# A change to a kernel

A Trainium2 kernel in raw Bass. Each change is traced through the code before it is run; then its result is given, and at the end why.

## The inputs

From the reference program:

~~~python
D_MODEL = 1024
BATCH = 1
SEQ = 256
DEPTH = 2
EPS = 1e-6
HEAD_DIM = 64
ROPE_THETA = 10000.0
BLOCK = 128
SWA_HEADS = 8
SWA_KV_HEADS = 2
SWA_WINDOW = BLOCK
DSA_HEADS = 8
DSA_KV_HEADS = 2
IDX_HEADS = 4
IDX_DIM = 64
DSA_TOPK = 256
RET_HEADS = 4
RET_KEY_DIM = 64
RET_VAL_DIM = 128
RET_CHUNK = 128
POOL_WINDOWS = (2, 4, 8, 16)
POOL_GROUP_DIM = 128
N_BRANCH = 4
BRANCH_WIDTH = 512
MEM_LEN = 256
X_HEADS = 4
X_HEAD_DIM = D_MODEL // X_HEADS
D_FF = (7 * D_MODEL) // 2
N_EXPERTS = 8
TOP_K = 2
IN_SIZES = (
    SWA_HEADS * HEAD_DIM, SWA_KV_HEADS * HEAD_DIM, SWA_KV_HEADS * HEAD_DIM,
    DSA_HEADS * HEAD_DIM, DSA_KV_HEADS * HEAD_DIM, DSA_KV_HEADS * HEAD_DIM,
    IDX_HEADS * IDX_DIM, IDX_DIM, IDX_HEADS,
    RET_HEADS * RET_KEY_DIM, RET_HEADS * RET_KEY_DIM, RET_HEADS * RET_VAL_DIM, RET_HEADS * RET_VAL_DIM,
    len(POOL_WINDOWS) * POOL_GROUP_DIM,
    N_BRANCH * D_MODEL,
)
D_IN = sum(IN_SIZES)
kernel_name = "hybrid_gated_parallel_mixer_block"
def setup_inputs(seed: int = 0) -> dict:
    key = jax.random.key(seed)
    ks = jax.random.split(key, 24)
    f32 = jnp.float32
    n_dense = (DEPTH + 1) // 2
    n_moe = DEPTH // 2
    n_pool = len(POOL_WINDOWS)
    xw = X_HEADS * X_HEAD_DIM
    def dense(k, shape, fan_in):
        return jax.random.normal(k, shape, f32) * (fan_in ** -0.5)
    def gain(k, shape, scale=0.02):
        return 1.0 + scale * jax.random.normal(k, shape, f32)
    return {
        "x": jax.random.normal(ks[0], (BATCH, SEQ, D_MODEL), f32),
        "mem": jax.random.normal(ks[1], (BATCH, MEM_LEN, D_MODEL), f32),
        "positions": jnp.arange(SEQ, dtype=jnp.int32)[None, :]
        + jax.random.randint(ks[2], (BATCH, 1), 0, 1024, dtype=jnp.int32),
        "norm_mix": gain(ks[3], (DEPTH, D_MODEL)),
        "w_in": dense(ks[4], (DEPTH, D_MODEL, D_IN), D_MODEL),
        "attn_sink": 0.5 * jax.random.normal(ks[5], (DEPTH, SWA_HEADS), f32),
        "w_branch": dense(ks[6], (DEPTH, N_BRANCH, BRANCH_WIDTH, D_MODEL), BRANCH_WIDTH),
        "w_out": dense(ks[7], (DEPTH, D_MODEL, D_MODEL), D_MODEL),
        "pool_w": dense(ks[8], (DEPTH, n_pool, POOL_GROUP_DIM, POOL_GROUP_DIM), POOL_GROUP_DIM),
        "pool_scale": gain(ks[9], (DEPTH, n_pool * POOL_GROUP_DIM), 0.1),
        "norm_cross": gain(ks[10], (DEPTH, D_MODEL)),
        "norm_mem": gain(ks[11], (DEPTH, D_MODEL)),
        "w_xq": dense(ks[12], (DEPTH, D_MODEL, xw), D_MODEL),
        "w_xkv": dense(ks[13], (DEPTH, D_MODEL, 2 * xw), D_MODEL),
        "w_xo": dense(ks[14], (DEPTH, xw, D_MODEL), xw),
        "norm_ffn": gain(ks[15], (DEPTH, D_MODEL)),
        "dense_w_gu": dense(ks[16], (n_dense, D_MODEL, 2 * D_FF), D_MODEL),
        "dense_w_down": dense(ks[17], (n_dense, D_FF, D_MODEL), D_FF),
        "router_w": dense(ks[18], (n_moe, D_MODEL, N_EXPERTS), D_MODEL),
        "moe_w_gu": dense(ks[19], (n_moe, N_EXPERTS, D_MODEL, 2 * D_FF), D_MODEL),
        "moe_w_down": dense(ks[20], (n_moe, N_EXPERTS, D_FF, D_MODEL), D_FF),
        "norm_final": gain(ks[21], (D_MODEL,)),
    }
def setup_inputs(seed=0):
    import zlib
    import numpy as np
    out = dict(_drawn_inputs(seed))
    spreads = {}
    factors = {'attn_sink': 4.372, 'norm_cross': 2.667, 'norm_final': 2.747}
    for name, (base, spread) in spreads.items():
        noise = np.random.default_rng([zlib.crc32(name.encode()), seed]).standard_normal(out[name].shape)
        drawn = base * np.exp(spread * noise) if base else spread * noise
        out[name] = __import__('jax').numpy.asarray(drawn.astype(out[name].dtype))
    for name, factor in factors.items():
        out[name] = (out[name] * factor).astype(out[name].dtype)
    return out
~~~

## The kernel

This version passes the check below. Parts that the changes do not touch are left out, as marked.

~~~python
import math
from contextlib import ExitStack
import numpy as np
import concourse.bass as bass
from concourse import mybir
F32 = mybir.dt.float32
F32R = mybir.dt.float32r
I32 = mybir.dt.int32
U32 = mybir.dt.uint32
ALU = mybir.AluOpType
ACT = mybir.ActivationFunctionType
AX = mybir.AxisListType
P = 128
# ... lines 14 to 57 left out
        elif c.name not in ("idx", "xo1"):
# ... lines 59 to 69 left out
        self.sem, self.steps = sem, list(steps)
    def at(self, turn, step):
        return turn * len(self.steps) + (self.steps.index(step) + 1)
# ... lines 73 to 97 left out
def build(nc, x_in, mem_in, positions, norm_mix, w_in, attn_sink, w_branch, w_out, pool_w, pool_scale,
          norm_cross, norm_mem, w_xq, w_xkv, w_xo, norm_ffn, dense_w_gu, dense_w_down, router_w,
          moe_w_gu, moe_w_down, norm_final, out):
    DEPTH, D = norm_mix.shape
    T = x_in.shape[1]
    NT = T // P
# ... lines 104 to 122 left out
    with ctx:
# ... lines 124 to 129 left out
        def sem(name):
            return ctx.enter_context(nc.semaphore(name))
        x = sb("x", [P, NT, D])
        tok, tok_low = sb_shared("tok", [P, NT, D], "tok_low", [P, NT * D])
        memT, expert_lo0 = sb_shared("memT", [P, KD, T], "expert_lo0", [P, 4 * UNIT])
        stat0 = sb("stat0", [P, 2, 8, T], F32R)
        stat1 = sb("stat1", [P, 2, 8, T], F32R)
# ... lines 137 to 167 left out
        ones, triu, slots_iota = pool_m1[:, 0, :], pool_m1[:, 1, :], pool_m1[:, 2, :]
# ... lines 169 to 226 left out
        slot_of = sb("slot_of", [P, NT, 8])
# ... lines 228 to 247 left out
        bank = [ctx.enter_context(nc.psum_tensor(f"bank{i}", [P, 512], F32)) for i in range(8)]
# ... lines 249 to 294 left out
        mem_split = Signal(sem("mem_split"), ["low", "high"])
# ... lines 296 to 337 left out
        got_landed = sem("got_landed")
        y_stored = sem("y_stored")
        back_landed = sem("back_landed")
        back_added = sem("back_added")
# ... lines 342 to 347 stand in the diff
        first_rows = sem("first_rows")
        route_dve = sem("route_dve")
        route_act = sem("route_act")
# ... lines 351 to 432 left out
        def gain_at(layer, kind, k):
            col = ("mix", "cross", "mem", "ffn").index(kind) * 16 + layer * 8 + k
            return gains[:, col:col + 1]
# ... lines 436 to 451 left out
        def f32_of(ap):
            return ap.bitcast(F32)
        @block.sync
        def _(sp):
# ... lines 456 to 513 left out
            for o in range(len(JOB)):
                load_expert(0, o, job_base(0), o < SLOTS)
                if o == STORE_AT:
                    sp.wait_ge(tokens_act, 1)
                    sp.dma_start(h_rows.rearrange("(t p) d -> p t d", p=P), tok[:, :, :]).then_inc(rows_stored, 16)
# ... lines 519 to 537 left out
            sp.dma_start(out[0, 0:P, :], tok[:, 0, :]).then_inc(stored, 16)
            for half in range(2):
                cols = slice(half * 512, (half + 1) * 512)
                sp.wait_ge(final_rows, 2 + half)
                sp.dma_start(out[0, P:T, cols], tok[:, 1, cols]).then_inc(stored, 16)
            sp.wait_ge(stored, 16 * 3)
        @block.gpsimd
        def _(gp):
            made = [0]
            def step(ins):
                made[0] += 1
                ins.then_inc(const_step, 1)
# ... lines 550 to 600 left out
            def added(layer, name, t, out, a, b):
                gp.tensor_tensor(out, a, b, ALU.add).then_inc(rope_add.sem, 1)
# ... lines 603 to 641 left out
            with gp.Fori(1, n_jobs) as j:
                gp.wait_ge(gather_full.sem, gather_full.at(j - 1, "high"))
# ... lines 644 to 650 left out
            for t in range(NT):
# ... lines 652 to 656 left out
                for c in range(2):
                    gp.tensor_tensor(x[:, t, :], x[:, t, :], tok[:, c, :], ALU.add).then_inc(back_added, 1)
                    gp.wait_ge(back_added, 2 * t + c + 1)
        @block.scalar
        def _(act):
            def hi(b, width=UNIT):
                act.wait_ge(raw_landed[slot(b)], landed_at(b))
                act.wait_ge(block_used, number(b) + 1)
                act.activation(w_hi[:, slot(b), :, 0:width], raw[:, slot(b), :, 0:width], ACT.Copy).then_inc(hi_done, 1)
            def expert_hi_of(b):
                act.wait_ge(raw_landed[slot(b)], landed_at(b))
                act.wait_ge(block_used, number(b) + 1)
                act.activation(expert_hi(b), expert_raw(b), ACT.Copy).then_inc(hi_done, 1)
# ... lines 670 to 685 left out
            def root_of_mean(own, other, turn, step):
                act.wait_ge(other.sem, other.at(turn, step))
                act.activation(rt[:, :], ss[:, :], ACT.Sqrt, bias=eps_sb[:, 0:1], scale=1.0 / D).then_inc(own.sem, 1)
# ... lines 689 to 691 left out
            def split_gain(layer, name, dst, kind, q):
                act.wait_ge(small_full.sem, full_at(layer, name))
                for i, k in enumerate((2 * q, 2 * q + 1)):
                    ins = act.activation(dst[:, 0, k, :], small(layer, name)[:, i * T:(i + 1) * T], ACT.Copy,
                                         scale=gain_at(layer, kind, k))
                ins.then_inc(act_hi.sem, 1)
            def split_pool(layer, i):
                act.wait_ge(small_full.sem, full_at(layer, f"pooly{i}"))
                for j in range(2):
                    g = 2 * i + j
                    ins = act.activation(stat1[:, 0, g, :], small(layer, f"pooly{i}")[:, j * T:(j + 1) * T], ACT.Copy,
                                         scale=gains[:, 64 + 4 * layer + g:65 + 4 * layer + g])
                ins.then_inc(act_hi.sem, 1)
            def split_rows(layer, name, dst, t):
                act.wait_ge(small_full.sem, full_at(layer, name))
                act.activation(dst[:, :, t * P:(t + 1) * P],
                                         small(layer, name)[:, :].rearrange("p (k n) -> p k n", k=4), ACT.Copy).then_inc(act_hi.sem, 1)
            def split_branch(layer, letter, k0, user):
                act.wait_ge(bank_sem(layer, f"o_{letter.lower()}1"), emptied_at(layer, f"o_{letter.lower()}1"))
                act.wait_ge(block_used, chunk_at(layer, user))
                for t in range(NT):
                    act.activation(stat1[:, 0, k0:k0 + 4, t * P:(t + 1) * P], branch_of(letter, t), ACT.Copy).then_inc(act_hi.sem, 1)
            def split_pair(layer, name, dst, q):
                act.wait_ge(small_full.sem, full_at(layer, name))
                act.activation(dst[:, 0, 2 * q:2 * q + 2, :],
                                         small(layer, name)[:, :].rearrange("p (k n) -> p k n", k=2), ACT.Copy).then_inc(act_hi.sem, 1)
# ... lines 718 to 721 left out
            def copy_small(layer, name, dst, n):
                act.wait_ge(small_full.sem, full_at(layer, name))
                src = small(layer, name)[:, 0:n * P].rearrange("p (k n) -> p k n", k=n)
                act.activation(dst, src, ACT.Copy).then_inc(bank_sem(layer, name), 1)
            def evac(layer, c, dst, rs, func=ACT.Copy):
                act.wait_ge(block_used, chunk_at(layer, c.name))
                act.activation(dst[:, 0], acc(c, 0)[:, :], func, scale=rs[:, 0:1])
                act.activation(dst[:, 1], acc(c, 1)[:, :], func, scale=rs[:, 1:2]).then_inc(acc_free[c.parity].sem, 1)
            def exps(layer, g):
# ... lines 731 to 733 left out
                for h in range(8):
                    ins = act.activation(scores[:, h, 0:nk], scores[:, h, 0:nk], ACT.Exp, bias=snm[:, h:h + 1],
                                         scale=0.125, accum_out=ssum[:, h:h + 1])
# ... lines 737 to 740 left out
            def relu(layer, name, lo, nk):
                act.wait_ge(small_full.sem, full_at(layer, name))
                (act.activation(relu_sb[:, lo:4:2, 0:nk],
                                       small(layer, name)[:, 0:2 * nk].rearrange("p (h n) -> p h n", h=2), ACT.Relu,
                                       scale=0.125)).then_inc(bank_sem(layer, name), 1)
# ... lines 746 to 762 left out
            def retention_sums(layer):
# ... lines 764 to 770 left out
                act.activation(rrt[:, :, :], rss[:, :, :], ACT.Sqrt, bias=eps_sb[:, 0:1], scale=1.0 / P).then_inc(ret_act.sem, 1)
# ... lines 772 to 779 left out
            def split_small(layer, name, dst):
                act.wait_ge(small_full.sem, full_at(layer, name))
                act.activation(dst, small(layer, name)[:, :].rearrange("p (k n) -> p k n", k=dst.shape[1]), ACT.Copy).then_inc(act_hi.sem, 1)
# ... lines 783 to 795 left out
            def first_layer_extras(name, i):
                if (name, i) == ("kv", 0):
                    for q in range(4):
                        act.wait_ge(small_full.sem, full_at(0, f"w{q}"))
                        act.activation(memT[:, 2 * q:2 * q + 2, :], small(0, f"w{q}")[:, :].rearrange("p (k n) -> p k n", k=2),
                                       ACT.Copy).then_inc(bank_sem(0, f"w{q}"), 1)
                    act.wait_ge(consts_ready, 3)
                    for h in range(4):
                        lg = float(np.log1p(-np.float32(2.0 ** (-5.0 - h))))
                        act.activation(decay[:, h, :], sel_mask[:, 0:T].bitcast(I32), ACT.Exp, scale=lg).then_inc(trig_step, 1)
                elif (name, i) == ("pu", 1):
                    act.wait_ge(trig_dve, TRIG_REDUCED)
                    act.activation(sin1[:, :, :], red, ACT.Sin).then_inc(trig_step, 1)
                    act.activation(nsin1[:, :, :], red, ACT.Sin, scale=-1.0).then_inc(trig_step, 1)
# ... lines 810 to 818 left out
            def work(layer, name, i):
# ... lines 820 to 829 left out
                elif at == ("idx", 1):
                    if layer == 0:
                        act.wait_ge(trig_step, TRIG_SINES)
                    for j in range(2):
                        act.wait_ge(small_full.sem, full_at(layer, f"pool{j}"))
                        (act.activation(pooled_t[:, 2 * j:2 * j + 2, :],
                                               small(layer, f"pool{j}")[:, :].rearrange("p (g n) -> p g n", g=2), ACT.Copy)).then_inc(bank_sem(layer, f"pool{j}"), 1)
# ... lines 837 to 959 left out
            def router_rows(name, q):
                act.wait_ge(small_full.sem, full_at(1, name))
                for i, k in enumerate((2 * q, 2 * q + 1)):
                    ins = act.activation(feed_t[:, k, :], small(1, name)[:, i * T:(i + 1) * T], ACT.Copy,
                                         scale=gain_at(1, "ffn", k))
                ins.then_inc(bank_sem(1, name), 1)
            def dense_work(which, u, i):
# ... lines 967 to 970 left out
                if which == "g" and i == 1:
                    if u == 0:
                        act.wait_ge(norm_dve.sem, norm_dve.at(0, "ffn inv"))
# ... lines 974 to 983 left out
                if (which, u, i) == ("d", UNITS - 1, 1):
                    split_gain(1, "h0", stat0, "mix", 0)
                    split_gain(1, "h1", stat0, "mix", 1)
            def hidden_turned(u, first):
                act.wait_ge(dense_tr.sem, dense_tr.at(u, "tr"))
                for t in range(NT):
                    src = bank[first + t][:, :].rearrange("p (k n) -> p k n", k=4)
                    ins = act.activation(hidden_t(0, u)[:, :, t * P:(t + 1) * P], src, ACT.Copy)
                ins.then_inc(dense_hi.sem, 1)
            def expert_work(j, o, first, last):
                which, v, i = JOB[o]
                turn = j * XUNITS + v
                if which == "g" and last_piece(v, i):
                    act.wait_ge(block_used, used_at((job_base(j), o)))
                    if v or not first:
# ... lines 999 to 1004 left out
                elif first and (which, v, i) == ("d", 1, 1):
                    act.wait_ge(tables_full, 1)
                    act.activation(last_pick_t, bank[4][:, P:P + T].rearrange("p (t n) -> p t n", t=NT), ACT.Copy).then_inc(last_pick_turned, 1)
                elif (which, v, i) == ("d", XUNITS - 2, 1):
                    expert_turned(turn + 1, v + 1)
                elif (which, v, i) == ("d", XUNITS - 1, 0) and not last:
                    gathered(j + 1, 0)
                elif (which, v, i) == ("d", XUNITS - 1, 1):
                    if not last:
                        gathered(j + 1, 1)
                    act.wait_ge(y_first_full.sem, y_first_full.at(j, "y"))
                    act.wait_ge(gate_ready.sem, gate_ready.at(j, "gate"))
                    if not first:
                        act.wait_ge(y_stored, j * 16)
                    act.activation(y_sb[:, 0:512], bank[6][:, :], ACT.Copy, scale=gate_now[:, 0:1]).then_inc(y_first_copied.sem, 1)
                    act.wait_ge(block_used, used_at((job_base(j), o)))
                    act.activation(y_sb[:, 512:1024], bank[7][:, :], ACT.Copy, scale=gate_now[:, 0:1]).then_inc(y_copied.sem, 1)
            def expert_turned(turn, v):
                act.wait_ge(ffn_tr.sem, ffn_tr.at(turn, "tr"))
                for h in range(XW[v] // 512):
                    ins = act.activation(expert_hid_t(0, v)[:, 4 * h:4 * h + 4, :],
                                         bank[4 + h][:, :].rearrange("p (k n) -> p k n", k=4), ACT.Copy)
                ins.then_inc(ffn_hi.sem, 1)
            def gathered(j, i):
                act.wait_ge(gather_full.sem, gather_full.at(j, ("low", "high")[i]))
                for k in range(4):
# ... lines 1031 to 1036 stand in the diff
                    if first and JOB[o] == ("g", 0, 1):
                        act.wait_ge(route_dve, ROUTE_DIFF)
                        act.activation(rt_exp, rt_diff, ACT.Exp).then_inc(route_act, 1)
                    if not last or o + LEAD < len(JOB):
                        expert_hi_of((job_base(j), o + LEAD))
            def first_block_hi(kt):
                if kt % 2 == 0:
                    act.wait_ge(raw_landed[0] if kt else first_landed, 16)
                act.wait_ge(block_used, 1)
                act.activation(w_hi[:, 0, kt, :], raw[:, 0, kt, :], ACT.Copy).then_inc(hi_done if kt == 3 else first_hi, 1)
# ... lines 1047 to 1051 left out
            act.activation(rrt[:, 0, 0:1], eps_sb[:, :], ACT.Copy)
            act.wait_ge(setup_free, 1)
            split_gain(0, "h0", stat0, "mix", 0)
            first_block_hi(0)
            first_block_hi(1)
            split_gain(0, "h1", stat0, "mix", 1)
# ... lines 1058 to 1060 left out
            split_gain(0, "h2", stat0, "mix", 2)
            split_gain(0, "h3", stat0, "mix", 3)
# ... lines 1063 to 1075 left out
                    for n, step in enumerate(DENSE):
                        dense_work(*step)
                        hi_planned(MIX_BLOCKS + n + LEAD)
            act.wait_ge(norm_dve.sem, norm_dve.at(1, "ffn inv"))
# ... lines 1080 to 1087 stand in the diff
            with act.Fori(1, n_jobs - 1) as j:
                expert_job(j, False)
            expert_job(n_jobs - 1, False, True)
            act.activation(rrt[:, 0, 0:1], eps_sb[:, :], ACT.Sqrt)
            act.wait_ge(scatter_added, 2)
            act.activation(tok[:, 0, :], x[:, 0, :], ACT.Square, accum_out=ss[:, 0:1]).then_inc(ends_act.sem, 1)
            act.wait_ge(ends_act.sem, ends_act.at(0, "sq0"))
            act.activation(rt[:, 0:1], ss[:, 0:1], ACT.Sqrt, bias=eps_sb[:, 0:1], scale=1.0 / D).then_inc(ends_act.sem, 1)
            act.wait_ge(scatter_added, 3)
            act.activation(tok[:, 1, 0:512], x[:, 1, 0:512], ACT.Square, accum_out=ss[:, 1:2]).then_inc(ends_act.sem, 1)
            act.wait_ge(ends_act.sem, ends_act.at(0, "sq1"))
            act.wait_ge(ends_dve.sem, ends_dve.at(0, "rest"))
            act.activation(rt[:, 1:2], ss[:, 1:2], ACT.Sqrt, bias=rrs[:, 0, 0:1], scale=1.0 / D).then_inc(ends_act.sem, 1)
        @block.vector
        def _(dve):
            def lo(b, width=UNIT):
                dve.wait_ge(hi_done, number(b) + 1)
                dve.tensor_tensor(in_place_lo(b)[:, :, 0:width], raw[:, slot(b), :, 0:width],
                                  f32_of(w_hi[:, slot(b), :, 0:width]), ALU.subtract).then_inc(lo_done, 1)
# ... lines 1107 to 1114 left out
            def expert_lo(b):
                dve.wait_ge(hi_done, number(b) + 1)
                dve.wait_ge(block_used, number(b) + (1 + SLOTS - EXPERT_LO))
                dve.tensor_tensor(expert_low(b), expert_raw(b), f32_of(expert_hi(b)), ALU.subtract).then_inc(lo_done, 1)
# ... lines 1119 to 1168 left out
            def split_rows(layer, name, k0, t):
                dve.wait_ge(act_hi.sem, act_hi.at(layer, name))
                cols = slice(t * P, (t + 1) * P)
                (dve.tensor_tensor(stat1[:, 1, k0:k0 + 4, cols],
                                          small(layer, name)[:, :].rearrange("p (k n) -> p k n", k=4),
                                          f32_of(stat1[:, 0, k0:k0 + 4, cols]), ALU.subtract)).then_inc(bank_sem(layer, name), 1)
# ... lines 1175 to 1181 left out
            def split_pair(layer, name, dst, q):
                dve.wait_ge(act_hi.sem, act_hi.at(layer, name))
                (dve.tensor_tensor(dst[:, 1, 2 * q:2 * q + 2, :],
                                          small(layer, name)[:, :].rearrange("p (k n) -> p k n", k=2),
                                          f32_of(dst[:, 0, 2 * q:2 * q + 2, :]), ALU.subtract)).then_inc(bank_sem(layer, name), 1)
# ... lines 1187 to 1193 left out
            def rotate(layer, name):
# ... lines 1195 to 1199 left out
                for t in range(NT):
                    if n:
                        dve.wait_ge(rope_add.sem, rope_add.at(layer, f"{ROPE_CHUNKS[n - 1]}{t}"))
                    src, scale = acc(c, t), rs_mix[:, t:t + 1]
# ... lines 1204 to 1226 left out
            def rank_weighed(layer, t):
# ... lines 1228 to 1239 left out
                dve.tensor_tensor(w, w, mask_c[:, T - nk:T], ALU.add).then_inc(rank.sem, 1)
# ... lines 1241 to 1249 left out
            def rank_masked(layer, t):
# ... lines 1251 to 1257 left out
                dve.tensor_tensor(m, m, mask_c[:, T - nk:T], ALU.add).then_inc(rank.sem, 1)
            def soft_start(layer, g):
# ... lines 1260 to 1272 left out
                for i in range(banks):
# ... lines 1274 to 1276 left out
                    (dve.tensor_tensor(scores[:, h:h + hn, 0:nk],
                                              small(layer, name)[:, :].rearrange("p (h n) -> p h n", h=hn),
                                              mask.rearrange("p (a n) -> p a n", a=1).broadcast_to([P, hn, nk]),
                                              ALU.add)).then_inc(bank_sem(layer, name), 1)
# ... lines 1281 to 1284 left out
                if g[0] == "a":
# ... lines 1286 to 1291 left out
                    dve.tensor_tensor(sds[:, :], sink_sb[:, layer, :], sm[:, :], ALU.subtract).then_inc(sig.sem, 1)
                else:
                    dve.tensor_scalar(snm[:, :], smx[:, :], -0.125, None, ALU.mult).then_inc(sig.sem, 1)
            def soft_end(layer, g):
                sig = soft_dve[g]
                if g[0] == "a":
                    dve.wait_ge(soft_act[g].sem, soft_act[g].at(layer, "sink exp"))
                    dve.tensor_tensor(ssum[:, :], ssum[:, :], ses[:, :], ALU.add).then_inc(sig.sem, 1)
# ... lines 1300 to 1334 left out
            def gated(layer, name):
# ... lines 1336 to 1344 left out
                if branch != "D":
                    dve.tensor_tensor(merged[:, :, cols], merged[:, :, cols], gate[:, :, :], ALU.add).then_inc(up_added.sem, 1)
# ... lines 1347 to 1377 left out
            def split_small(layer, name, low, high):
                dve.wait_ge(act_hi.sem, act_hi.at(layer, name))
                dve.tensor_tensor(low, small(layer, name)[:, :].rearrange("p (k n) -> p k n", k=low.shape[1]),
                                  f32_of(high), ALU.subtract).then_inc(bank_sem(layer, name), 1)
# ... lines 1382 to 1584 left out
            def expert_work(j, o, first, last):
                which, v, i = JOB[o]
                turn = j * XUNITS + v
                if which == "u" and last_piece(v, i):
                    dve.wait_ge(ffn_silu.sem, ffn_silu.at(turn, "silu"))
                    dve.wait_ge(block_used, used_at((job_base(j), o)))
                    if v or not first:
# ... lines 1592 to 1598 left out
                elif (which, v, i) == ("d", 1 if first else 0, 3):
                    if first:
# ... lines 1601 to 1606 left out
                elif (which, v, i) == ("d", XUNITS - 1, 0) and not last:
                    gathered(j + 1, 0)
                elif (which, v, i) == ("d", XUNITS - 1, 1) and not last:
                    gathered(j + 1, 1)
            def expert_turned(turn, v):
                dve.wait_ge(ffn_hi.sem, ffn_hi.at(turn, "hi"))
                for h in range(XW[v] // 512):
                    tiles = slice(4 * h, 4 * h + 4)
                    ins = dve.tensor_tensor(expert_hid_t(1, v)[:, tiles, :], bank[4 + h][:, :].rearrange("p (k n) -> p k n", k=4),
                                            f32_of(expert_hid_t(0, v)[:, tiles, :]), ALU.subtract)
                ins.then_inc(ffn_lo.sem, 1)
            def scattered(t, half):
                dve.wait_ge(scatter_full, 2 * t + half + 1)
                xs = x[:, t, half * 512:(half + 1) * 512]
                dve.tensor_tensor(xs, xs, bank[2 + 2 * half + t][:, :], ALU.add).then_inc(scatter_added, 1)
# ... lines 1622 to 1626 left out
            def gathered(j, i):
                dve.wait_ge(gather_hi.sem, gather_hi.at(j, ("low", "high")[i]))
                for k in range(4):
                    kt = 4 * i + k
                    ins = dve.scalar_tensor_tensor(out=stat0[:, 1, kt, 0:P], in0=bank[4 + i][:, k * P:(k + 1) * P],
# ... lines 1632 to 1637 stand in the diff
                return rt_area[:, at:at + NT * n].rearrange("p (t e) -> p t e", t=NT)
            top, idx, idx_f = of_tokens(16), of_tokens(32), of_tokens(48)
            member, places, junk = of_tokens(96), of_tokens(144), of_tokens(160)
            chosen = rt_area[:, 64:96].rearrange("p (t k e) -> p t k e", t=NT, k=2)
            rt_gate = rt_area[:, 128:132].rearrange("p (t k) -> p t k", t=NT)
            count, over_e, incl, earlier, sel = (rt_area[:, a:a + 8] for a in (176, 184, 192, 200, 208))
# ... lines 1644 to 1647 left out
            def route():
                made[0] = 0
                dve.wait_ge(route_full, 1)
# ... lines 1651 to 1656 left out
                step(dve.tensor_tensor(chosen, slots_iota[:, 0:8].rearrange("p (t k e) -> p t k e", t=1, k=1).broadcast_to([P, NT, 2, 8]),
                                       idx_f[:, :, 0:2].rearrange("p t (k e) -> p t k e", e=1).broadcast_to([P, NT, 2, 8]), ALU.is_equal))
                step(dve.tensor_tensor(member, chosen[:, :, 0, :], chosen[:, :, 1, :], ALU.add))
# ... lines 1660 to 1666 stand in the diff
            def route_gates():
                for t in range(NT):
                    ins = dve.scalar_tensor_tensor(out=rt_diff[:, t:t + 1], in0=top[:, t, 1:2], scalar=top[:, t, 0:1],
                                                   in1=rs_ffn[:, t:t + 1], op0=ALU.subtract, op1=ALU.mult)
# ... lines 1671 to 1677 stand in the diff
                step(dve.tensor_scalar(w1, rt_exp, 1.0, None, ALU.add))
                step(dve.reciprocal(w1, w1))
                step(dve.tensor_tensor(w2, w1, rt_exp, ALU.mult))
            def route_overfull():
                step(dve.tensor_scalar(over_e, count, float(P), None, ALU.is_gt))
                step(dve.tensor_copy(incl[:, 0:1], over_e[:, 0:1]))
                for e in range(1, 8):
                    step(dve.tensor_tensor(incl[:, e:e + 1], incl[:, e - 1:e], over_e[:, e:e + 1], ALU.add))
                step(dve.tensor_tensor(earlier, incl, over_e, ALU.subtract))
# ... lines 1687 to 1694 left out
            def route_places(t):
                if t == 0:
                    step(dve.tensor_copy(expert, idx_f[:, :, 0:2]))
                for c in range(2):
                    step(dve.scalar_tensor_tensor(out=junk[:, 0, :], in0=chosen[:, t, c, :], scalar=1.0, in1=slot_of[:, t, :],
# ... lines 1700 to 1702 left out
            def route_jobs():
                step(dve.tensor_scalar(spill, place, float(P), None, ALU.is_ge))
                step(dve.scalar_tensor_tensor(out=place, in0=spill, scalar=-float(P), in1=place, op0=ALU.mult, op1=ALU.add))
                step(dve.scalar_tensor_tensor(out=extra, in0=extra, scalar=float(E), in1=expert, op0=ALU.add, op1=ALU.subtract))
                step(dve.tensor_tensor(extra, extra, spill, ALU.mult))
                step(dve.tensor_tensor(the_job, extra, expert, ALU.add))
            def route_rows():
                step(dve.tensor_scalar(last_job, incl[:, 7:8], float(E - 1), None, ALU.add))
                step(dve.tensor_scalar(other, the_job, last_job, None, ALU.not_equal))
                step(dve.scalar_tensor_tensor(out=row, in0=the_job, scalar=float(P), in1=place, op0=ALU.mult, op1=ALU.add))
                step(dve.scalar_tensor_tensor(out=row, in0=row, scalar=float(P), in1=other, op0=ALU.add, op1=ALU.mult))
                step(dve.tensor_copy(token_row[:, :].rearrange("p (t k) -> p t k", t=NT), row))
                step(dve.scalar_tensor_tensor(out=other, in0=other, scalar=NO_SLOT, in1=place, op0=ALU.mult, op1=ALU.add))
# ... lines 1716 to 1749 left out
            def expert_job(j, first, last=False):
                for o in range(len(JOB)):
                    expert_work(j, o, first, last)
                    if first:
# ... lines 1754 to 1760 left out
            for kt in range(4):
                if kt % 2 == 0:
                    split_gain(0, f"h{kt // 2}", stat0, "mix", kt // 2)
                dve.wait_ge(hi_done if kt == 3 else first_hi, 1 if kt == 3 else kt + 1)
                ins = dve.tensor_tensor(low_in_place[:, 0, kt, :], raw[:, 0, kt, :], f32_of(w_hi[:, 0, kt, :]), ALU.subtract)
                ins.then_inc(lo_done if kt == 3 else first_lo, 1)
            lo_planned(1)
            split_gain(0, "h2", stat0, "mix", 2)
            split_gain(0, "h3", stat0, "mix", 3)
# ... lines 1770 to 1777 left out
            for layer in range(DEPTH):
# ... lines 1779 to 1783 left out
                if layer == 0:
                    for n, step_ in enumerate(DENSE):
                        dense_work(*step_)
# ... lines 1787 to 1794 stand in the diff
            with dve.Fori(1, n_jobs - 1) as j:
                expert_job(j, False)
            expert_job(n_jobs - 1, False, True)
            dve.wait_ge(back_added, 2 * NT)
# ... lines 1799 to 1802 left out
            dve.scalar_tensor_tensor(out=tok[:, 1, 512:1024], in0=x[:, 1, 512:1024], scalar=1.0, in1=x[:, 1, 512:1024],
                                     op0=ALU.mult, op1=ALU.mult, accum_out=rss[:, 0, 0:1]).then_inc(ends_dve.sem, 1)
            dve.wait_ge(ends_dve.sem, ends_dve.at(0, "sq"))
            dve.tensor_scalar(rrs[:, 0, 0:1], rss[:, 0, 0:1], 1.0 / D, EPS, ALU.mult, ALU.add).then_inc(ends_dve.sem, 1)
# ... lines 1807 to 1810 left out
            dve.scalar_tensor_tensor(out=tok[:, 0, :], in0=x[:, 0, :], scalar=rs_mix[:, 0:1], in1=final_gain,
# ... lines 1812 to 1815 left out
            for half in range(2):
                cols = slice(half * 512, (half + 1) * 512)
                dve.scalar_tensor_tensor(out=tok[:, 1, cols], in0=x[:, 1, cols], scalar=rs_mix[:, 1:2], in1=final_gain[:, cols],
                                         op0=ALU.mult, op1=ALU.mult).then_inc(final_rows, 1)
        @block.tensor
        def _(pe):
            def product(dst, stationary, k, cols, b, low, kt, n, start, stop):
                x_hi, x_lo = stationary[:, 0, k, cols], stationary[:, 1, k, cols]
                wh, wl = w_hi[:, slot(b), kt, 0:n], low[:, kt, 0:n]
# ... lines 1825 to 1827 left out
            def consume(b, stationary, k0, dsts, n, first, last, low=in_place_lo, between=None, signal_rows=False):
# ... lines 1829 to 1831 left out
                for t, dst in enumerate(dsts):
                    if t and between is not None:
                        between()
                    for kt in range(4):
                        if opening and t == 0:
                            opening_piece(kt)
                        ins = product(dst[:, 0:n], stationary, k0 + kt, slice(t * P, (t + 1) * P), b, low(b), kt, n,
# ... lines 1839 to 1842 left out
            def opening_piece(kt):
                if kt % 2 == 0:
                    emptied(0, f"h{kt // 2}")
                if kt < 3:
                    pe.wait_ge(first_lo, kt + 1)
# ... lines 1848 to 1887 left out
            def outs_of(layer, g):
# ... lines 1889 to 1892 left out
                for k in range(t + 1):
                    for r in range(2):
                        rows = slice(r * 64, r * 64 + 64)
                        first = r * 4 * (t + 1) + k
# ... lines 1897 to 1980 left out
            def cross_outs(layer, i):
# ... lines 1982 to 1984 left out
                for h in (2 * i, 2 * i + 1):
                    b = opened(layer, f"xt{h}")
                    for d in range(2):
                        for k in range(2):
                            dst = b[:, d * T:(d + 1) * T].rearrange("p (t n) -> p t n", t=NT)
                            high = v_hi[:, k, h * T + d * P:h * T + (d + 1) * P]
                            low = v_lo[i][:, k, (h - 2 * i) * T + d * P:(h - 2 * i) * T + (d + 1) * P]
# ... lines 1992 to 2014 left out
            def after(layer, name, i):
# ... lines 2016 to 2112 left out
                    cross_outs(layer, 1)
                elif at == ("xo1", 1) and layer:
                    router_products(0)
                    feed_rows(layer, 1)
# ... lines 2117 to 2125 stand in the diff
                    pe.wait_ge(inputs_landed, 2 * 16)
                    pe.wait_ge(consts_ready, 5)
                for k in range(4 * half, 4 * half + 4):
                    if k % 2 == 0:
# ... lines 2130 to 2133 left out
                if half:
                    ins.then_inc(route_full, 1)
            def ready(layer, name, i):
# ... lines 2137 to 2144 left out
                elif name == "xkv0":
                    pe.wait_ge(mem_split.sem, mem_split.at(layer, "high" if i else "low"))
            def stationary_of(name):
                if name.startswith("up"):
                    return stat1, (0 if name[2] in "DA" else 4)
                if name.startswith("xkv") or name.startswith("xo"):
                    return stat1, 0
                return stat0, 0
# ... lines 2153 to 2162 left out
            def turn_hidden(u, first):
                pe.wait_ge(dense_hid.sem, dense_hid.at(u, "hid"))
                for t in range(NT):
                    for k in range(4):
                        ins = pe.transpose(bank[first + t][:, k * P:(k + 1) * P], hid[:, t, k * P:(k + 1) * P], ident[:, :])
# ... lines 2168 to 2173 left out
            def dense_unit_block(which, u, i):
                b = dense_block(which, u, i)
                if which == "d":
# ... lines 2177 to 2180 left out
                    consume(b, stat1, 4 * (u % 2), [bank[4 + 2 * i + t] for t in range(NT)], UNIT, True, True,
# ... lines 2182 to 2190 left out
                consume(b, stat0, 4 * i, [bank[2 * "gu".index(which) + t] for t in range(NT)], UNIT, i == 0, i == 1)
# ... lines 2192 to 2197 left out
            def expert_products(b, dsts, stationary, k0, cols, ktiles, first, last):
                wh, wl = expert_hi(b), expert_low(b)
                for k in range(ktiles):
                    x_hi, x_lo = stationary[:, 0, k0 + k, cols], stationary[:, 1, k0 + k, cols]
                    for h, dst in enumerate(dsts):
                        at = slice((k * len(dsts) + h) * 512, (k * len(dsts) + h) * 512 + 512)
                        start, stop = first and k == 0, last and k == ktiles - 1
# ... lines 2205 to 2218 left out
            def expert_block(j, o, first):
                which, v, i = JOB[o]
                turn, b = j * XUNITS + v, (job_base(j), o)
# ... lines 2222 to 2229 stand in the diff
                    pe.wait_ge(ffn_hid.sem, ffn_hid.at(turn - 1, "hid"))
                elif which == "d" and i == 0:
                    pe.wait_ge(ffn_lo.sem, ffn_lo.at(turn, "lo"))
                    if v == 0 and not first:
                        pe.wait_ge(y_copied.sem, y_copied.at(j - 1, "y"))
                pe.wait_ge(lo_done, number(b) + (1 + SLOTS))
                if (which, v) == ("d", XUNITS - 1) and last_piece(v, i):
                    last_products(b, [bank[6], bank[7]], stat1, 2 * i, slice((v % 2) * P, (v % 2) * P + P), 2)
                elif which == "d":
                    expert_products(b, [bank[6], bank[7]], stat1, 2 * i, slice((v % 2) * P, (v % 2) * P + P),
                                    2, v == 0 and i == 0, False)
                else:
                    two, ktiles = 2 * "gu".index(which), KD // pieces(v)
                    expert_products(b, [bank[two + h] for h in range(XW[v] // 512)], stat0, ktiles * i, slice(0, P),
                                    ktiles, i == 0, last_piece(v, i))
            def expert_after(j, o, first, last):
                which, v, i = JOB[o]
                turn = j * XUNITS + v
                if which == "g" and v and last_piece(v, i):
                    if v == 3 and first:
# ... lines 2250 to 2252 left out
                elif first and (which, v, i) == ("d", 1, 1):
# ... lines 2254 to 2263 left out
                    turn_gathered(1)
            def turn_expert(turn, v):
                pe.wait_ge(ffn_hid.sem, ffn_hid.at(turn, "hid"))
# ... lines 2267 to 2279 stand in the diff
                    ins = pe.transpose(bank[4 + i][:, k * P:(k + 1) * P], got[:, kt * P:(kt + 1) * P], ident[:, :])
                ins.then_inc(gather_full.sem, 1)
            def slot_tables():
# ... lines 2283 to 2292 left out
            def expert_job(j, first, last=False):
                for o in range(len(JOB)):
                    expert_block(j, o, first)
                    expert_after(j, o, first, last)
# ... lines 2297 to 2304 left out
            for layer in range(DEPTH):
                for c, i in ORDER:
                    mix_block(layer, c, i)
                if layer == 0:
                    for step in DENSE:
# ... lines 2310 to 2325 stand in the diff
            with pe.Fori(1, n_jobs - 1) as j:
                expert_job(j, False)
            expert_job(n_jobs - 1, False, True)
            pe.wait_ge(y_first_copied.sem, y_first_copied.at(n_jobs - 1, "y"))
# ... lines 2330 to 2352 left out
~~~

## The check

Each version is built for the chip and then run in the instruction-level simulator with its race detector on. The run must end, and the outputs must be finite and agree with the reference within bounds. A version can fail by a data race, a semaphore race, a deadlock, NaN or inf, wrong values, a read of memory that it has not written, or a refusal by the build. The simulator fills memory that was never written with NaN and refuses most reads of bytes that still belong to an earlier tile.

## Change 1, to the kernel above

~~~diff
--- before.py
+++ after.py
@@ -342,6 +342,9 @@
         gather_full = Signal(sem("gather_full"), ["low", "high"])
         gather_hi = Signal(sem("gather_hi"), ["low", "high"])
         gather_lo = Signal(sem("gather_lo"), ["low", "high"])
+        first_turned = sem("first_turned")
+        first_turned_hi = sem("first_turned_hi")
+        first_turned_lo = sem("first_turned_lo")
         scatter_full = sem("scatter_full")
         scatter_added = sem("scatter_added")
         route_full = sem("route_full")
@@ -1031,6 +1034,15 @@
                     ins = act.activation(stat0[:, 0, 4 * i + k, 0:P], bank[4 + i][:, k * P:(k + 1) * P], ACT.Copy,
                                          scale=gain_at(1, "ffn", 4 * i + k))
                 ins.then_inc(gather_hi.sem, 1)
+            def first_gathered(q):
+                if q % 2:
+                    act.wait_ge(gather_full.sem, gather_full.at(0, ("low", "high")[q // 2]))
+                else:
+                    act.wait_ge(first_turned, q // 2 + 1)
+                for k in (2 * q, 2 * q + 1):
+                    ins = act.activation(stat0[:, 0, k, 0:P], bank[4 + q][:, (k % 2) * P:(k % 2 + 1) * P], ACT.Copy,
+                                         scale=gain_at(1, "ffn", k))
+                ins.then_inc(gather_hi.sem if q % 2 else first_turned_hi, 1)
             def expert_job(j, first, last=False):
                 for o in range(len(JOB)):
                     expert_work(j, o, first, last)
@@ -1080,8 +1092,8 @@
             act.activation(tok[:, 0, :], x[:, 0, :], ACT.Copy, scale=rs_ffn[:, 0:1])
             act.activation(tok[:, 1, :], x[:, 1, :], ACT.Copy, scale=rs_ffn[:, 1:2]).then_inc(tokens_act, 1)
             hi_planned(len(PLANNED) - 1 + LEAD)
-            gathered(0, 0)
-            gathered(0, 1)
+            for q in range(4):
+                first_gathered(q)
             expert_job(0, True)
             act.wait_ge(routed, 1)
             n_jobs = act.value_load(route_i[0:1, 3:4], min_val=0, max_val=3) + E
@@ -1632,6 +1644,16 @@
                                                    scalar=gain_at(1, "ffn", kt), in1=f32_of(stat0[:, 0, kt, 0:P]),
                                                    op0=ALU.mult, op1=ALU.subtract)
                 ins.then_inc(gather_lo.sem, 1)
+            def first_gathered(q):
+                if q % 2:
+                    dve.wait_ge(gather_hi.sem, gather_hi.at(0, ("low", "high")[q // 2]))
+                else:
+                    dve.wait_ge(first_turned_hi, q // 2 + 1)
+                for k in (2 * q, 2 * q + 1):
+                    ins = dve.scalar_tensor_tensor(out=stat0[:, 1, k, 0:P], in0=bank[4 + q][:, (k % 2) * P:(k % 2 + 1) * P],
+                                                   scalar=gain_at(1, "ffn", k), in1=f32_of(stat0[:, 0, k, 0:P]),
+                                                   op0=ALU.mult, op1=ALU.subtract)
+                ins.then_inc(gather_lo.sem if q % 2 else first_turned_lo, 1)
             def step(ins):
                 link(ins, route_dve)
             def of_tokens(at, n=8):
@@ -1660,7 +1682,7 @@
                 assert made[0] == ROUTE_MEMBER, made
                 step(dve.tensor_scalar(places, member, -NO_SLOT, NO_SLOT, ALU.mult, ALU.add))
                 dve.wait_ge(route_full, 2)
-                step(dve.tensor_tensor(slot_of[:, :, :], places, bank[6][:, 0:16].rearrange("p (t e) -> p t e", t=NT), ALU.add))
+                step(dve.tensor_tensor(slot_of[:, :, :], places, bank[3][:, 0:16].rearrange("p (t e) -> p t e", t=NT), ALU.add))
                 for t in range(NT):
                     ins = dve.tensor_scalar(pick[:, t, :], slots_iota, slot_of[:, t, 0:1], None, ALU.is_equal)
                 ins.then_inc(pick_ready, 1)
@@ -1671,7 +1693,7 @@
                 step(ins)
                 assert made[0] == ROUTE_DIFF, made
                 dve.wait_ge(route_full, 3)
-                step(dve.tensor_copy(count, bank[6][:, 16:24]))
+                step(dve.tensor_copy(count, bank[2][:, 0:8]))
             def route_weights():
                 w1, w2 = rt_gate[:, :, 0], rt_gate[:, :, 1]
                 dve.wait_ge(route_act, 1)
@@ -1787,8 +1809,8 @@
                         lo_planned(MIX_BLOCKS + n + LEAD)
             route()
             first_expert_lows(len(PLANNED) - 1)
-            gathered(0, 0)
-            gathered(0, 1)
+            for q in range(4):
+                first_gathered(q)
             expert_job(0, True)
             dve.wait_ge(routed, 1)
             n_jobs = dve.value_load(route_i[0:1, 3:4], min_val=0, max_val=3) + E
@@ -2117,9 +2139,9 @@
                     keep_clock(3)
                     router_products(1)
                     keep_clock(9)
-            def keep_clock(n):
+            def keep_clock(n, into=2):
                 for k in range(n):
-                    pe.matmul(bank[2][:, :].rearrange("p (k n) -> p k n", k=2), stat1[:, 0, 0, 0:P], stat1[:, 0, 0:2, :],
+                    pe.matmul(bank[into][:, :].rearrange("p (k n) -> p k n", k=2), stat1[:, 0, 0, 0:P], stat1[:, 0, 0:2, :],
                               start=True, stop=True)
             def router_products(half):
                 if half == 0:
@@ -2222,8 +2244,16 @@
                 if which == "g" and i == 0:
                     if v or not first:
                         pe.wait_ge(ffn_silu.sem, ffn_silu.at(turn - 1, "silu"))
-                    if v == 0:
+                    if v == 0 and first:
+                        pe.wait_ge(first_turned_lo, 1)
+                    elif v == 0:
                         pe.wait_ge(gather_lo.sem, gather_lo.at(j, "low"))
+                elif (which, v, i) == ("g", 0, 1) and first:
+                    pe.wait_ge(gather_lo.sem, gather_lo.at(j, "low"))
+                elif (which, v, i) == ("g", 0, 2) and first:
+                    pe.wait_ge(first_turned_lo, 2)
+                elif (which, v, i) == ("g", 0, 3) and first:
+                    pe.wait_ge(gather_lo.sem, gather_lo.at(j, "high"))
                 elif (which, v, i) == ("g", 0, 2):
                     pe.wait_ge(gather_lo.sem, gather_lo.at(j, "high"))
                 elif which == "u" and i == 0 and (v or not first):
@@ -2267,13 +2297,12 @@
                 for k in range(XW[v] // P):
                     ins = pe.transpose(bank[4 + k // 4][:, (k % 4) * P:(k % 4) * P + P], x_hid[:, k * P:(k + 1) * P], ident[:, :])
                 ins.then_inc(ffn_tr.sem, 1)
-            def gather(i):
-                for k in range(4):
-                    kt = 4 * i + k
+            def gather(q):
+                for kt in (2 * q, 2 * q + 1):
                     for t in range(NT):
-                        ins = pe.matmul(bank[4 + i][:, k * P:(k + 1) * P], tok[:, t, kt * P:(kt + 1) * P],
+                        ins = pe.matmul(bank[4 + q][:, (kt % 2) * P:(kt % 2 + 1) * P], tok[:, t, kt * P:(kt + 1) * P],
                                         pick[:, t, :], start=(t == 0), stop=(t == NT - 1))
-                ins.then_inc(gather_full.sem, 1)
+                ins.then_inc(gather_full.sem if q % 2 else first_turned, 1)
             def turn_gathered(i):
                 for k in range(4):
                     kt = 4 * i + k
@@ -2310,16 +2339,16 @@
                         dense_unit_block(*step)
             member = rt_area[:, 96:112].rearrange("p (t e) -> p t e", t=NT)
             pe.wait_ge(route_dve, ROUTE_MEMBER)
-            pe.matmul(bank[6][:, 0:8], triu, member[:, 0, :], start=True, stop=True)
-            pe.matmul(bank[6][:, 8:16], triu, member[:, 1, :], start=True, stop=False)
-            pe.matmul(bank[6][:, 8:16], ones, member[:, 0, :], start=False, stop=True).then_inc(route_full, 1)
-            keep_clock(4)
+            pe.matmul(bank[3][:, 0:8], triu, member[:, 0, :], start=True, stop=True)
+            pe.matmul(bank[3][:, 8:16], triu, member[:, 1, :], start=True, stop=False)
+            pe.matmul(bank[3][:, 8:16], ones, member[:, 0, :], start=False, stop=True).then_inc(route_full, 1)
+            pe.matmul(bank[2][:, 0:8], ones, member[:, 0, :], start=True, stop=False)
+            pe.matmul(bank[2][:, 0:8], ones, member[:, 1, :], start=False, stop=True).then_inc(route_full, 1)
+            keep_clock(2, 0)
             pe.wait_ge(tokens_act, 1)
             pe.wait_ge(pick_ready, 1)
-            gather(0)
-            gather(1)
-            pe.matmul(bank[6][:, 16:24], ones, member[:, 0, :], start=True, stop=False)
-            pe.matmul(bank[6][:, 16:24], ones, member[:, 1, :], start=False, stop=True).then_inc(route_full, 1)
+            for q in range(4):
+                gather(q)
             expert_job(0, True)
             pe.wait_ge(routed, 1)
             n_jobs = pe.value_load(route_i[0:1, 3:4], min_val=0, max_val=3) + E
~~~

### Trace

1. The diff, hunk by hunk.
 - Three new semaphores: `first_turned`, `first_turned_hi`, `first_turned_lo`.
 - ACT gets `first_gathered(q)`. It reads `bank[4 + q][:, 0:256]`, writes `stat0[:, 0, 2q:2q+2, 0:P]`, and replaces the two `gathered(0, i)` calls.
 - DVE gets `first_gathered(q)`, which writes `stat0[:, 1, ...]` from the same banks.
 - `slot_of` now reads bank 3 instead of bank 6, and `count` reads `bank[2][:, 0:8]` instead of `bank[6][:, 16:24]`.
 - `keep_clock` takes a target bank.
 - `expert_block` gets a wait for each piece of the first `g` unit.
 - `gather` works by quarters, in banks 4 to 7.
 - The rank matmuls go to bank 3. The count matmuls go to bank 2 and move ahead of the gathers. `keep_clock(2, 0)` replaces `keep_clock(4)`.

2. Quarter indices. For q=0, PE writes kt 0 and 1 into bank 4 columns 0:128 and 128:256. For q=1, kt 2 and 3 go to bank 5; for q=3, kt 6 and 7 go to bank 7. ACT and DVE use `(k % 2) * P` with k in `(2 * q, 2 * q + 1)`, the same map. The gain index is k on both engines. Each kt opens with `start=(t == 0)` and closes at t=1 before the next opens, so a later start in the same bank clears no bits still needed. The values agree with the former layout.

3. Semaphore counts.
 - PE adds `first_turned` at q=0 and 2 (values 1, 2) and `gather_full` at q=1 and 3 (values 1, 2).
 - ACT waits `q // 2 + 1` = 1, then `at(0, "low")` = 1, then 2, then `at(0, "high")` = 2. DVE follows the same pattern on the `_hi` counters.
 - At the end `gather_full`, `gather_hi` and `gather_lo` stand at 2 each, as the two old calls left them. Job 1 therefore still waits for 3 and 4, and GpSimd's `gather_full.at(j - 1, "high")` keeps its meaning.
 - Each counter has a single incrementing engine, so no two increments compete.

4. Does each g piece wait for all the k tiles it reads? `ktiles = KD // pieces(v)`. The old wait for "high" stood at `("g", 0, 2)`, where tile 4 must begin, so unit 0 has four pieces of two tiles. Piece 0 waits `first_turned_lo` 1 (tiles 0, 1). Piece 1 waits gather low (2, 3). Piece 2 waits `first_turned_lo` 2 (4, 5). Piece 3 waits gather high (6, 7). For later jobs the first-only arms are false and the old `("g", 0, 2)` arm is reached. The low half's count implies ACT's high half, because DVE waited for it.

5. Same-bank conflicts in the gather. PE may write bank 5 while ACT reads bank 4, and DVE may read bank 4 while ACT reads bank 5. Those are different banks. Within one bank ACT waits for PE's last matmul and DVE waits for ACT's last copy. The Trainium skill's PSUM page says two engines collide on one bank and quadrant, and none do here.

6. Next writers of banks 4 to 7. `turn_expert` writes banks 4 and 5 after `ffn_hid` of turn 0; the first `d` writes banks 6 and 7 after `ffn_lo`. Both come after PE's own wait for `gather_lo` high at `("g", 0, 3)`, which is the end of DVE's q=3 read and, DVE being FIFO, of all earlier quarters. Banks 6 and 7 are free in time.

7. The rank in bank 3. The third matmul increments `route_full` to 2 and `slot_of` waits for 2. While DVE reads bank 3, PE writes bank 2, then bank 0. The next writer of bank 3 is the `u` products. Before these PE has waited `pick_ready`, issued by DVE after `slot_of`. Closed.

8. The count in bank 2. The pair ends with `route_full` 3, which `route_gates` awaits, so the value is ready before the read. Moving it before the gathers needs only `member`, covered by `ROUTE_MEMBER`. The read itself happens later: `route_gates` is not in `route()` nor before `expert_job(0, True)` in the printed DVE sequence, so its call lies in the omitted part of the first job.

9. Can unit 0's `u` overwrite bank 2 before `count` is copied? For `first` and v=0 the arm `which == "u" and i == 0 and (v or not first)` is skipped, leaving only `lo_done` for that block. In the old version bank 6 was next written by `d`, much later, so this margin has shrunk.
 ACT does `wait_ge(route_dve, ROUTE_DIFF)` at `("g", 0, 1)` before it issues `expert_hi_of` for `o + LEAD`. The lo for such a block waits for that hi, so on DVE it must stand after `ROUTE_DIFF`, and `count` is copied next in the same function. With g's four pieces first, `u` begins at o=4. For LEAD up to 3, its hi is made at o=1 or later, after that wait. Then PE's `lo_done` wait implies the count read. The values of LEAD and the order of JOB are omitted; with a longer lead this chain would not close it. The printed lines show no failure, but this stays the weakest place.

10. Older contents of banks 0, 3 and 7. The new early writes rest on PE's `ROUTE_MEMBER` wait. DVE reads before `route()` are finished by then, its queue being FIFO. ACT's feed copies must have ended for `router_products` to have consumed `feed_t`; the exact bank names there are omitted. `keep_clock` into bank 0 is followed by `g` on the same engine with `start` at k=0, so the scratch values are discarded.

11. Operands and progress. ACT and DVE read fp32 PSUM and write SBUF, with one PSUM tensor input per DVE instruction. PE now issues counts without new waits. ACT reaches `first_gathered` after `hi_planned` and DVE after its lows, as before. PE's waits on `first_turned_lo` have producers that depend only on PE's gathers, issued earlier. No cycle appears.

12. Weighing. Indices, counts and handoffs all match. The riskiest new access is the DVE read of bank 2 for `count` against the first `u` products. The ACT wait on `ROUTE_DIFF` at `("g", 0, 1)`, chained through hi and lo to `lo_done`, closes it for a modest lead. The forecast is a pass, with a PSUM race in bank 2 as the likeliest failure.

Verdict before the run: it passes the check (chance of passing: 75 in 100).

### Result

The version passed the check. It also gave the right result on a Trainium2 chip.

## Why change 1 passed

A near version failed with a data race:

~~~text
PsumBankConflict: PSUM bank conflict (core 0): DVE READ(bank6) and the earlier PE WRITE(bank6) both use PSUM bank 6, partitions 0-31, and nothing orders them: the earlier instruction is PE instruction #4767 and engine DVE is only synchronized with PE instructions through #4765.
Prior Instruction I-11266 :  PE Matmult out=[dt.float32@bank6_set+16:[[512, 128], [1, 8]]] in=[dt.float32@heads_t_set+3944:[[4352, 128], [1, 8]], dt.float32@pool_m1_set:[[512, 128], [1, 128]]] start_tensor_calc=False stop_tensor_calc=True tile_size=(128, 128) tile_position=(0, 0)  update:S[route_full]++1
[cut]
~~~

From that version to this one (the hunks that bear on the fault; 3 others are left out):

~~~diff
--- before.py
+++ after.py
@@ -1683,5 +1683,5 @@
                 step(dve.tensor_scalar(places, member, -NO_SLOT, NO_SLOT, ALU.mult, ALU.add))
                 dve.wait_ge(route_full, 2)
-                step(dve.tensor_tensor(slot_of[:, :, :], places, bank[6][:, 0:16].rearrange("p (t e) -> p t e", t=NT), ALU.add))
+                step(dve.tensor_tensor(slot_of[:, :, :], places, bank[3][:, 0:16].rearrange("p (t e) -> p t e", t=NT), ALU.add))
                 for t in range(NT):
                     ins = dve.tensor_scalar(pick[:, t, :], slots_iota, slot_of[:, t, 0:1], None, ALU.is_equal)
@@ -1694,5 +1694,5 @@
                 assert made[0] == ROUTE_DIFF, made
                 dve.wait_ge(route_full, 3)
-                step(dve.tensor_copy(count, bank[6][:, 16:24]))
+                step(dve.tensor_copy(count, bank[2][:, 0:8]))
             def route_weights():
                 w1, w2 = rt_gate[:, :, 0], rt_gate[:, :, 1]
@@ -2140,7 +2140,7 @@
                     router_products(1)
                     keep_clock(9)
-            def keep_clock(n):
+            def keep_clock(n, into=2):
                 for k in range(n):
-                    pe.matmul(bank[2][:, :].rearrange("p (k n) -> p k n", k=2), stat1[:, 0, 0, 0:P], stat1[:, 0, 0:2, :],
+                    pe.matmul(bank[into][:, :].rearrange("p (k n) -> p k n", k=2), stat1[:, 0, 0, 0:P], stat1[:, 0, 0:2, :],
                               start=True, stop=True)
             def router_products(half):
@@ -2340,10 +2340,10 @@
             member = rt_area[:, 96:112].rearrange("p (t e) -> p t e", t=NT)
             pe.wait_ge(route_dve, ROUTE_MEMBER)
-            pe.matmul(bank[6][:, 0:8], triu, member[:, 0, :], start=True, stop=True)
-            pe.matmul(bank[6][:, 8:16], triu, member[:, 1, :], start=True, stop=False)
-            pe.matmul(bank[6][:, 8:16], ones, member[:, 0, :], start=False, stop=True).then_inc(route_full, 1)
-            pe.matmul(bank[6][:, 16:24], ones, member[:, 0, :], start=True, stop=False)
-            pe.matmul(bank[6][:, 16:24], ones, member[:, 1, :], start=False, stop=True).then_inc(route_full, 1)
-            keep_clock(2)
+            pe.matmul(bank[3][:, 0:8], triu, member[:, 0, :], start=True, stop=True)
+            pe.matmul(bank[3][:, 8:16], triu, member[:, 1, :], start=True, stop=False)
+            pe.matmul(bank[3][:, 8:16], ones, member[:, 0, :], start=False, stop=True).then_inc(route_full, 1)
+            pe.matmul(bank[2][:, 0:8], ones, member[:, 0, :], start=True, stop=False)
+            pe.matmul(bank[2][:, 0:8], ones, member[:, 1, :], start=False, stop=True).then_inc(route_full, 1)
+            keep_clock(2, 0)
             pe.wait_ge(tokens_act, 1)
             pe.wait_ge(pick_ready, 1)
~~~

Moving the count matmuls ahead of the gathers puts them beside DVE's `slot_of` read. DVE issues that read after `dve.wait_ge(route_full, 2)`, which the third rank matmul meets. PE goes straight on to the counts and first waits for DVE's ranking at `pe.wait_ge(pick_ready, 1)`.

In the near version rank and count share `bank[6]`. The message has DVE synchronized through PE #4765 and conflicting with #4767, the write at bank 6 offset 16 that updates `route_full`. With that offset and its `start_tensor_calc=False`, #4767 is the second count matmul, and #4765, two before it, is the third rank matmul. The `count` copy waits for `route_full` 3, which #4767 itself raises, so the reader is the `slot_of` addition. Disjoint columns do not help: the PSUM page's rule is one bank and quadrant, and the message applies it at bank 6, partitions 0-31.

Here `pe.matmul(bank[3][:, 0:8], triu, ...)` and `pe.matmul(bank[2][:, 0:8], ones, ...)` put rank and count in different banks, and `slot_of` reads bank 3. Since `keep_clock` normally writes bank 2, `keep_clock(2, 0)` also spares the count before `dve.tensor_copy(count, bank[2][:, 0:8])`. The kernel before the change kept both in bank 6 safely: its counts came after `pe.wait_ge(pick_ready, 1)`, which DVE raises after `slot_of`.

The trace in hindsight. The forecast was right. Step 7 decided it: "While DVE reads bank 3, PE writes bank 2, then bank 0." Step 12 ranked the later `count` read against the first `u` products as riskiest, whereas the near version's message names bank 6 with the count write, the pair that step 7 separates. Step 10 did not state that `keep_clock` left in bank 2 would overwrite the count; `keep_clock(2, 0)` prevents it. Step 9 rested on the unprinted LEAD and JOB, and step 10 on omitted earlier users of banks 0, 3 and 7. The pass settles both doubts for the simulated run; the chip run settles only that its result was right.

To carry over. When PE matmuls are moved ahead of a wait on DVE, check which bank DVE may still be reading on an earlier semaphore count, and that filler matmuls do not overwrite a result not yet read; disjoint columns of one bank do not make it safe.
